# A change to a kernel

A Trainium2 kernel in raw Bass. Each change is traced through the code before it is run; then its result is given, and at the end why.

## The inputs

From the reference program:

~~~python
D_MODEL = 1024
BATCH = 1
SEQ = 512
DEPTH = 2
CHUNK = 64
MIX_WIDTH = D_MODEL
ATT_HEADS = 8
ATT_HEAD_DIM = 64
ATT_WIDTH = ATT_HEADS * ATT_HEAD_DIM
LEFT_CHUNKS = 8
BAND = (LEFT_CHUNKS + 1) * CHUNK
REL_CLIP = 256
RET_HEADS = 4
RET_HEAD_DIM = 128
RET_WIDTH = RET_HEADS * RET_HEAD_DIM
SPLIT_WIDTHS = (ATT_WIDTH, ATT_WIDTH, ATT_WIDTH, ATT_WIDTH,
                RET_WIDTH, RET_WIDTH, RET_WIDTH, RET_WIDTH)
IN_WIDTH = sum(SPLIT_WIDTHS)
EPS = 1e-6
ROPE_BASE = 10000.0
NEG_INF = -1e30
DEPTH_2 = 1
D_MIX = D_MODEL
N_MIXERS = 4
GROUP_W = D_MIX // N_MIXERS
HEAD_DIM = 64
N_HEADS_GROUP = GROUP_W // HEAD_DIM
QK_SCALE = HEAD_DIM ** -0.5
POOL_WINDOWS = (2, 4, 8, 16)
POOL_CH = GROUP_W // len(POOL_WINDOWS)
MAX_WINDOW = 16
RWKV_DECAY_LORA = 64
RWKV_A_LORA = 64
RWKV_GATE_LORA = 128
RWKV_COLS = 3 * GROUP_W + RWKV_DECAY_LORA + RWKV_A_LORA + RWKV_GATE_LORA
RWKV_GN_EPS = 64e-5
GLA_GATE_LORA = 16
GLA_GATE_TAU = 16.0
GLA_COLS = 4 * GROUP_W + GLA_GATE_LORA
def setup_inputs(seed=0):
    out = dict(first_inputs(seed))
    for name, value in second_inputs(seed + 1).items():
        if name != "x":
            out[name + "_2"] = value
    return out
def setup_inputs(seed=0):
    import zlib
    import numpy as np
    out = dict(_drawn_inputs(seed))
    spreads = {}
    factors = {'rel_bias': 6.771,
     'pool_b_2': 8.0,
     'rwkv_w2_2': 2.879,
     'rwkv_k_k_2': 15.825,
     'rwkv_ln_w_2': 2.683,
     'rwkv_ln_b_2': 29.314}
    for name, (base, spread) in spreads.items():
        noise = np.random.default_rng([zlib.crc32(name.encode()), seed]).standard_normal(out[name].shape)
        drawn = base * np.exp(spread * noise) if base else spread * noise
        out[name] = __import__('jax').numpy.asarray(drawn.astype(out[name].dtype))
    for name, factor in factors.items():
        out[name] = (out[name] * factor).astype(out[name].dtype)
    return out
~~~

## The kernel

This version passes the check below. Parts that the changes do not touch are left out, as marked.

~~~python
import itertools
import math
from contextlib import ExitStack
import concourse.bass as bass
import numpy as np
from concourse import mybir
F32 = mybir.dt.float32
F32R = mybir.dt.float32r
I32 = mybir.dt.int32
ALU = mybir.AluOpType
ACT = mybir.ActivationFunctionType
AX_X = mybir.AxisListType.X
P = 128
SEQ = 512
D = 1024
KT = D // P
TT = SEQ // P
CHUNK = 64
# ... lines 19 to 26 left out
G = 256
# ... lines 28 to 31 left out
LEVELS = (64, 32, 16, 8, 4, 2, 1)
ORDER = (32, 16, 8, 4, 2, 1, 64, 128, 256)
HALF_E = math.exp(-0.5)
# ... lines 35 to 43 left out
TIME_BEFORE = {1: 0, 2: 1, MIX_NORM: 2, 4: MIX_NORM, LAST_NORM: 4}
ATT_STEPS = [(j, q) for j in range(ATT_HEADS // 2) for q in range(TT)]
# ... lines 46 to 50 left out
OUT_STEPS = ((0, 1, 0), (0, 1, 1), (1, 1, 0), (0, 0, 0), (0, 0, 1), (1, 1, 1), (1, 0, 0), (1, 0, 1))
COLS = {}
for _name, _n in (("gain0", 8), ("gain1", 8), ("final_gain", 8), ("norm_ffn1", 8), ("norm_mix", 8),
                  ("norm_ffn2", 8), ("norm_final", 8), ("pool_b", 2), ("pool_scale", 2),
                  ("rwkv_mu", 8), ("rwkv_w0", 2), ("rwkv_a0", 2), ("rwkv_k_k", 2), ("rwkv_k_a", 2),
                  ("rwkv_r_k", 2), ("gla_b", 2), ("hgrn_norm", 2), ("gla_norm", 2), ("lb_logits", 2), ("inv_freq", 1)):
    COLS[_name] = (sum(n for _, n in COLS.values()), _n)
N_COLS = sum(n for _, n in COLS.values())
N_SHARED = 128
MIXER = {"same_head": (0, 128), "before": (128, 64), "upto": (192, 64), "pairs": (256, 7 * 128),
         "pairs_ts": (1152, 64), "restart": (1216, 512), "chunk_pairs": (1728, 6 * 64), "chunk_ident": (2112, 64)}
# ... lines 62 to 71 stand in the diff
        ("inverse by S", "Pm,Gv,W1")):
    SHARED_BY.update((_name, _sem) for _name in _names.split(","))
class Signals:
    def __init__(self, nc, ctx, known):
        self.nc, self.ctx, self.known = nc, ctx, known
        self.sems, self.count, self.at, self.bank = {}, {}, {}, {}
# ... lines 78 to 86 left out
    def of(self, name, *key):
        if self.known is None:
            return self.sem(name), 1
        name, value = self.known[(name, *key)]
        return self.sem(name), value
class Engine:
    def __init__(self, e, signals):
        self.e, self.signals, self.last, self.seen = e, signals, None, {}
    def up(self, name, *key, by=1):
        s, sem = self.signals, SHARED_BY.get(name, name)
        s.count[sem] = s.count.get(sem, 0) + by
        s.at[(name, *key)] = self.last = (sem, s.count[sem])
        return s.sem(sem), by
# ... lines 100 to 102 left out
    def before(self):
        return self.signals.sem(self.last[0]), self.last[1]
    def wait_ge(self, sem, value):
        if value > self.seen.get(sem.name, 0):
            self.seen[sem.name] = value
            self.e.wait_ge(sem, value)
# ... lines 109 to 133 left out
        self.nc, self.names, self.at, self.end = nc, names, -(-at // 32) * 32, end
    def room(self, name, *shape, dt=F32):
        self.names[name] = self.names.get(name, 0) + 1
        size = -(-int(np.prod(shape)) * 4 // 32) * 32
        assert self.at + size <= self.end, (name, self.at + size, self.end)
        h = self.nc.alloc_sbuf_tensor_at(f"sb_{name}_{self.names[name]}", [P, *shape], dt, offset=self.at)
        self.at += size
        return h[(slice(None),) * (1 + len(shape))]
X_SYNC = 3
class Memory:
# ... lines 144 to 154 left out
        self.ident = self.shared
# ... lines 156 to 171 left out
        self.banks = [ctx.enter_context(nc.psum_tensor(f"bank{i}", [P, 512], F32)) for i in range(BANKS)]
# ... lines 173 to 175 left out
        for norm, at in ((FFN_NORM[0], self.gates_at), (FFN_NORM[1], self.scores_at)):
# ... lines 177 to 209 left out
    def feed_forward(self, r):
        m = Stage()
        m.h_high, m.h_low = (r.room(part, FT, SEQ, dt=F32R) for part in ("h_high", "h_low"))
        m.gate, m.up = r.room("gate", 2, SEQ), r.room("up", 2, SEQ)
        return m
    def mixers(self, region, rotary_at, xg_at, phase_at, end):
# ... lines 216 to 222 stand in the diff
        m.y_pool = r.room("y_pool", 2, SEQ)
        m.ga = r.room("ga", SEQ)
        m.y_tok = {name: r.room(f"y_{name}", TT, G) for name in ("hgrn", "rwkv", "gla")}
        m.y_feat = {name: flat(m.y_tok[name]).rearrange("p (f t) -> p f t", f=2) for name in ("hgrn", "gla")}
        m.key_sq = flat(m.y_tok["rwkv"]).rearrange("p (f n) -> p f n", f=2)
        first_at = r.at
        m.operands = {}
        for name in ("hgrn", "gla"):
            kq, c2 = r.room(f"kq_{name}", 2, 2, SEQ), r.room(f"c_{name}", 2, SEQ)
            k2, q2 = kq[:, 0], kq[:, 1]
            m.operands[name] = (q2, k2, c2, r.room(f"v_{name}", TT, 512))
# ... lines 234 to 248 left out
        m.mixed = r.room("mixed", 8, SEQ)
        m.shifted = r.room("shifted", 2, SEQ)
        r = region(xg_at, phase_at)
        m.kkE, m.rE, m.bI, m.kI = (r.room(n, 2, SEQ) for n in ("kkE", "rE", "bI", "kI"))
        tok_at = r.at
# ... lines 254 to 259 stand in the diff
        self.scores_at = first_at
        r = region(first_at, kept_at)
        m.M_rk, m.M_rb = (r.room(n, 4, TT * P)[:, :, 0:TT * CHUNK] for n in ("M_rk", "M_rb"))
        m.W2T = r.room("W2T", TT, 2, P)
        y_at = r.at
        two = lambda room: (room[:, :, 0:TT * CHUNK], room[:, :, TT * CHUNK:2 * TT * CHUNK])
# ... lines 266 to 268 left out
        m.Gv = flat(m.y_tok["rwkv"]).rearrange("p (h n) -> p h n", h=4)
        r = region(far_at, kept_at)
        m.W1, m.offset = r.room("W1", TT, G), r.room("offset", TT, G)
        r = region(y_at, kept_at)
        m.y_high, m.y_low = (r.room(n, KT, SEQ, dt=F32R) for n in ("y_high", "y_low"))
        free_k = flat(m.kI)
        m.S, m.S1, *m.fades = (tiles(free_k[:, n * 256:(n + 1) * 256]) for n in range(4))
        m.U = flat(m.kkE).rearrange("p (a b) -> p a b", b=G)
    def columns(self, name):
        at, n = COLS[name]
        return self.cols[:, at:at + n]
    def col(self, name, i, rows=slice(0, P)):
        if name == GAINS[MID_NORM]:
            return self.mid_gain[:, i:i + 1]
        at = COLS[name][0] + i
        return self.cols[rows, at:at + 1]
    def table(self, name):
        at, n = MIXER[name]
        return self.mix.mixer[:, at:at + n]
    def pairs(self, m):
        n = LEVELS.index(m)
        return self.table("pairs")[:, n * P:(n + 1) * P]
    def chunk_pairs(self, m):
        n = LEVELS.index(m) - 1
        return self.table("chunk_pairs")[:, n * CHUNK:(n + 1) * CHUNK]
    def pair_mask(self, m, n_tiles):
        v = halves(self.pairs(m), m, True)
        return v.unsqueeze(1).to_broadcast([P, n_tiles, v.shape[1], m])
class Stage:
    pass
def flat(ap):
    return ap.rearrange("p a b -> p (a b)")
def tiles(ap):
    return ap.rearrange("p (a b) -> p a b", b=P)
def chunks(ap):
    return ap.rearrange("p (a b) -> p a b", b=CHUNK)
def rows_of(c):
    return slice(CHUNK * c, CHUNK * c + CHUNK)
def in_chunk(t):
    return slice(CHUNK * t, CHUNK * t + CHUNK)
def groups_of(ap, b):
    return ap.rearrange("p (a b) -> p a b", b=b)
def over_tiles(ap, n=TT):
    return ap.unsqueeze(1).to_broadcast([P, n, ap.shape[-1]])
def halves(ap, m, right, dims="p (n c) -> p n c"):
    v = ap.rearrange(dims, c=2 * m) if "t" not in dims else ap.rearrange(dims, t=TT, c=2 * m)
    at = slice(m, 2 * m) if right else slice(0, m)
    return v[:, :, at] if len(v.shape) == 3 else v[:, :, :, at]
def by_halves(whole, left, right, size):
    n = 2 * SEQ // (2 * size)
    both = bass.AP(left.tensor, left.offset, [list(left.ap[0]), [2 * size, n], [right.offset + size - left.offset, 2],
                                              [1, size]])
    return whole.rearrange("p (n s c) -> p n s c", s=2, c=size), both
def head_tile(h):
    return slice(64 * (h % 2), 64 * (h % 2) + 64), h // 2
def near_slot(h):
    return 2 * (h % 2) + h // 2
def blk(i):
    return slice(i * P, (i + 1) * P)
# ... lines 328 to 337 left out
def tensor_engine(e, s, mem, units):
    p, of, bank = Engine(e, s), s.of, s.bank
    banks, x = mem.banks, mem.x
    emptied, held, turn, used = [None] * BANKS, set(), [0], [0]
    def take(key, freed_by):
        i = turn[0] % BANKS
        while i in held:
            turn[0] += 1
            i = turn[0] % BANKS
        turn[0] += 1
        if emptied[i]:
            p.wait_ge(*of(*emptied[i]))
        bank[key], emptied[i] = i, freed_by
        return i
# ... lines 352 to 354 left out
        bank[key], emptied[i] = i, freed_by
        held.discard(i)
        return i
    def group(out, pairs, *signal):
        for n, (lhsT, rhs) in enumerate(pairs):
            made = e.matmul(out, lhsT, rhs, start=n == 0, stop=n == len(pairs) - 1)
        if signal:
            made.then_inc(*p.up(*signal))
# ... lines 363 to 391 left out
        two = [(key, take(key, freed_by), next_unit()) for key, freed_by in outs]
# ... lines 393 to 454 left out
    def last_norm():
        n = LAST_NORM
        i = take(("rms", n), None)
        sums = ((("squares pooled", n, KT - 2), mem.square_sum), (("square", n, KT - 1), mem.square[:, (KT - 1) % 2, :]))
        for k, (made, squares) in enumerate(sums):
# ... lines 460 to 473 left out
        for k, sums in enumerate((mem.square_sum, mem.weighed_sum)):
# ... lines 475 to 478 left out
    def mid_spread():
# ... lines 480 to 483 left out
        p.wait_ge(*of("mid scaled"))
# ... lines 485 to 490 left out
    def layer(n):
# ... lines 492 to 504 left out
        def ret_scores(pair, j):
# ... lines 506 to 508 left out
            p.wait_ge(*of("rotated", n, "rk", pair))
            for part in range(2):
                for k in range(2):
# ... lines 512 to 514 left out
                    if part:
                        made.then_inc(*p.up("ret scores", n, 2 * pair + k, j))
# ... lines 517 to 599 left out
        for step, (g, half, pair) in enumerate(OUT_STEPS):
# ... lines 601 to 607 left out
            for f in two:
                for key in range(4):
                    c = blk((f % 2) * 4 + key)
                    p.wait_ge(*(of("ret low", n, TT - 1) if half else of("att low", n, key)))
# ... lines 612 to 630 left out
        for what, f in order[first:AHEAD]:
# ... lines 632 to 635 left out
        for what, f in order[AHEAD + 1:]:
# ... lines 637 to 649 left out
    def mixers():
# ... lines 651 to 658 left out
        def gram(what, two, left, right):
            out = [take((what, h), {"AT": ("XT made", 2, h), "X": ("X made", 2, h)}.get(what, (what, h))) for h in two]
            operand = operand_of[what]
            p.wait_ge(*of(operand, two[0] // 2) if operand == "bI" else of(operand))
            for t in range(TT):
                for c in (0, 1):
                    for h, i in zip(two, out):
# ... lines 666 to 669 left out
                        if t == TT - 1 and c:
                            made.then_inc(*p.up(what + " product", h))
# ... lines 672 to 677 left out
        def linear_attention(name, fill, before_last=None):
            q2, k2, c2, v2 = m.operands[name]
            fill(0)
            p.wait_ge(*of("decay summed", name, 1))
# ... lines 682 to 689 left out
            def scores(n):
                size, x2 = ORDER[n], m.E2[n % 2]
                p.wait_ge(*of("factors", name, n))
                if size <= 64:
                    two = [take(("pairs", name, n, k), ("pairs taken", name, n, k)) for k in range(2)]
                    for g in range(2):
                        for t in range(TT):
                            for k, i in enumerate(two):
# ... lines 698 to 700 left out
                                if g and t == TT - 1:
                                    made.then_inc(*p.up("pairs", name, n, k))
                else:
                    for two in HEAD_PAIRS:
                        out = [take(("pairs", name, n, h), ("far", name, n, h)) for h in two]
                        for k in range(2):
                            for h, i in zip(two, out):
# ... lines 708 to 714 left out
                                if k:
                                    made.then_inc(*p.up("pairs", name, n, h))
# ... lines 717 to 787 left out
        linear_attention("hgrn", fill_hgrn)
# ... lines 789 to 794 left out
        def key_norms():
            i = take(("key norm",), ("key floored",))
            p.wait_ge(*of("key squares"))
            for t in range(TT):
                for f in range(2):
                    at = 4 * t + 2 * f
                    group(banks[i][:, at:at + 2], [(m.key_sq[:, f, blk(t)], mem.table("same_head")[:, 0:P:64])], "key norm")
        def turn_keys():
            for f in range(2):
                i = take(("key turned", f), ("key scaled", f))
# ... lines 805 to 815 stand in the diff
                p.wait_ge(*of("rwkv sigmoid"))
                for j in range(2):
                    group(banks[i][:, j * G:(j + 1) * G], [(m.mixed[:, 7, blk(2 * half + j)], m.lora[:, 1, :])],
                          "gate out", half)
        projections = rwkv_steps()
        def fill_gla(n):
# ... lines 822 to 824 left out
            elif n < 6:
                next(projections)
                if n == 4:
                    key_norms()
                if n in (2, 4):
                    next(projections)
                if n == 5:
# ... lines 832 to 837 stand in the diff
        inverse(m, gram, turn_values)
        p.mark("TensorE at", "recurrence")
        recurrence(m)
    def inverse(m, gram, turn_values):
        def per_chunk(key, freed_by, left, right, out):
# ... lines 843 to 847 left out
        def chunk_of(ap):
            return lambda t, c: ap[rows_of(c), in_chunk(t)]
        whole = lambda b, t, c: b[rows_of(c), in_chunk(t)]
        def turn_operands(t):
            p.wait_ge(*of("kI"))
            for name, pair in (("tokA", (m.kkE, m.kI)), ("tokB", (m.bI, m.mixed[:, 4:6, :]))):
                i = take((name, t), (name, t))
                transposes(i, [pair[n // 2][:, n % 2, blk(t)] for n in range(4)], name + " turned", t)
        def bonus_sums(half):
            i = take(("bonus", half), ("bonus", half))
            p.wait_ge(*of("bonus products"))
            for t in (0, 1):
                for f in range(2):
                    at = 4 * t + 2 * f
                    group(banks[i][:, at:at + 2],
                          [(m.sigma[:, f, blk(2 * half + t)], mem.table("same_head")[:, 0:P:64])], "bonus in", half)
        gram("AT", HEAD_PAIRS[1], m.bI, m.kkE)
        gram("X", HEAD_PAIRS[1], m.kkE, m.bI)
        def gv_product(h):
            v_cols = slice(G + h * 64, G + (h + 1) * 64)
            p.wait_ge(*of("A_ak", h))
            p.wait_ge(*of("tokB", 1))
# ... lines 870 to 923 left out
        for two in HEAD_PAIRS:
# ... lines 925 to 1038 left out
def vector_engine(e, s, mem, units):
    v, of, x = Engine(e, s), s.of, mem.x
    done, used = [0], [0]
    def bank(*key):
        return mem.banks[s.bank[key]]
    def tt(out, a, b, op, *signal):
        v.wait_ge(*v.before())
        e.tensor_tensor(out, a, b, op).then_inc(*v.up(*signal))
    def ts(out, a, s1, s2, op0, op1, *signal):
        v.wait_ge(*v.before())
        e.tensor_scalar(out, a, s1, s2, op0, op1).then_inc(*v.up(*signal))
    def stt(out, a, scalar, b, op0, op1, *signal):
        v.wait_ge(*v.before())
        e.scalar_tensor_tensor(out=out, in0=a, scalar=scalar, in1=b, op0=op0, op1=op1).then_inc(*v.up(*signal))
    def recip(out, in_, *signal):
        v.wait_ge(*v.before())
        e.reciprocal(out, in_).then_inc(*v.up(*signal))
    def reduce(out, in_, *signal):
        v.wait_ge(*v.before())
        e.tensor_reduce(out, in_, AX_X, ALU.add).then_inc(*v.up(*signal))
    def scan(out, data, *signal):
        v.wait_ge(*v.before())
        e.tensor_tensor_scan(out, mem.table("restart"), data, 0.0, ALU.mult, ALU.add).then_inc(*v.up(*signal))
    def memset(out, value, *signal):
        if v.last:
            v.wait_ge(*v.before())
# ... lines 1065 to 1079 left out
    def use(n=1):
# ... lines 1081 to 1145 left out
    def rotary_tables():
# ... lines 1147 to 1151 left out
        v.wait_ge(*v.before())
# ... lines 1153 to 1159 left out
    def layer(n):
# ... lines 1161 to 1246 left out
        def scores(j, q):
# ... lines 1248 to 1250 left out
            for k in range(2):
# ... lines 1252 to 1254 left out
                if 4 * j + q >= 2:
                    before = ATT_STEPS[4 * j + q - 2]
                    v.wait_ge(*of("turned probs", n, 2 * before[0] + k, before[1]))
                v.wait_ge(*v.before())
# ... lines 1259 to 1266 left out
        def values(j):
            v.wait_ge(*of("values", n, j, TT - 1))
            v.wait_ge(*of("inverse rows", n, j))
# ... lines 1270 to 1299 left out
        for step, (g, half, pair) in enumerate(OUT_STEPS):
# ... lines 1301 to 1311 left out
    def feed_forward(w):
# ... lines 1313 to 1326 left out
        for f in range(FT):
# ... lines 1328 to 1331 left out
            v.wait_ge(*of("gate", w, f))
# ... lines 1333 to 1343 left out
    def mixers():
# ... lines 1345 to 1354 left out
        def linear_attention(name, fill, mix, between):
# ... lines 1356 to 1380 left out
            def factors(n):
                exps, k_and_q = by_halves(flat(m.E2[n % 2]), flat(k2), flat(q2), ORDER[n])
# ... lines 1383 to 1391 left out
            def scores(n):
# ... lines 1393 to 1395 left out
                for k in range(2):
                    data = bank("pairs", name, n, k)[:, :].rearrange("p (t n c) -> p t n c", t=2 * TT, c=size)
                    near = flat(m.near[:, 2 * k:2 * k + 2, :]).rearrange("p (t n c) -> p t n c", t=2 * TT, c=2 * size)
                    v.wait_ge(*of("pairs", name, n, k))
                    v.wait_ge(*v.before())
                    e.copy_predicated(near[:, :, :, size:], mem.pair_mask(size, 2 * TT).bitcast(I32),
                                      data).then_inc(*v.up("pairs taken", name, n, k))
# ... lines 1403 to 1416 left out
            def finish():
                squares = groups_of(flat(k2 if name == "hgrn" else mem.square), G)
                v.wait_ge(*of("mixed landed", name, 1))
# ... lines 1420 to 1431 left out
                v.wait_ge(*of("gate bent", name))
# ... lines 1433 to 1465 left out
        def gla_steps():
# ... lines 1467 to 1471 left out
            for f in range(2):
                v.wait_ge(*of("gla gate", f))
                ts(c2[:, f, :], bank("gla gate", f)[:, :], mem.col("gla_b", f), 0.0, ALU.add, ALU.min, "gla low", f)
            for f in range(2):
# ... lines 1476 to 1482 left out
                if f:
                    v.wait_ge(*of("gla logs"))
                    tt(flat(c2), flat(c2), flat(v2[:, 0:2, :]), ALU.subtract, *STEP)
# ... lines 1486 to 1493 left out
        finish_hgrn = linear_attention("hgrn", fill_hgrn, lambda n: None, lambda n: None)
# ... lines 1495 to 1497 left out
        def rwkv_steps():
            for f in range(8):
# ... lines 1500 to 1507 left out
                v.wait_ge(*of("rwkv own", f))
                stt(m.mixed[:, f, 1:], shifted[:, 0:SEQ - 1], mem.col("rwkv_mu", f), m.mixed[:, f, 1:],
                    ALU.mult, ALU.add, "rwkv mixed", f)
                yield
        rr, rk, kk, eI = m.mixed[:, 0:2, :], m.mixed[:, 2:4, :], m.bI, m.rE
# ... lines 1513 to 1523 stand in the diff
                v.wait_ge(*of("key turned", f))
# ... lines 1525 to 1535 stand in the diff
            first_triangles(m, 1)
        projections = rwkv_steps()
        def fill_gla(n):
            if n < 6:
                if n < 2:
# ... lines 1541 to 1546 left out
                    next(projections)
                    if n == 4:
                        floor_norms()
                    next(projections)
            elif n == 8:
                operand_steps()
# ... lines 1553 to 1559 stand in the diff
        v.wait_ge(*of(what + " product", h))
        tt(chunks(out), chunks(bank(what, h)[:, 0:TT * CHUNK]), over_tiles(mask), ALU.mult, what, h)
    def first_triangles(m, h):
        masked("AT", m.AT[:, h, :], h, mem.table("before"))
        for name, what, ap, mask in (("XT", "AT", m.XT, mem.chunk_pairs(1)), ("X", "X", m.X, mem.table("pairs_ts"))):
            v.wait_ge(*of(what + " product", h))
            v.wait_ge(*of(name + " preset", h))
            e.copy_predicated(chunks(ap[:, h, :]), over_tiles(mask).bitcast(I32),
                              chunks(bank(what, h)[:, 0:TT * CHUNK])).then_inc(*v.up(name + " made", 2, h))
    def inverse(m, finish_gla):
        first_triangles(m, 2)
        first_triangles(m, 3)
        finishing = finish_gla()
        def operand_steps():
            rr, rk, eI = m.mixed[:, 0:2, :], m.mixed[:, 2:4, :], m.rE
# ... lines 1575 to 1578 left out
            tt(m.kI, rk, eI, ALU.mult, "kI")
            yield
            for f in range(2):
                stt(m.sigma[:, f, :], rr[:, f, :], mem.col("rwkv_r_k", f), rk[:, f, :], ALU.mult, ALU.mult,
                    "bonus products")
            yield
            tt(m.rE, rr, m.eB, ALU.mult, "rE")
# ... lines 1586 to 1594 left out
        operands = operand_steps()
        for size in (2, 4, 8, 16, 32):
            def update(what, ap, right, h):
                part = halves(ap, size, right)
                v.wait_ge(*of(what + " step", size, h))
# ... lines 1600 to 1629 left out
    def recurrence(m):
# ... lines 1631 to 1655 left out
        def finish_tile(t):
# ... lines 1657 to 1669 left out
            v.wait_ge(*of("gate ready"))
# ... lines 1671 to 1674 left out
            rounded_low(m.y_low[part], tiles(bank("turned y", "rwkv", t)[:, 0:G]), m.y_high[part], "rwkv", t)
# ... lines 1676 to 1735 left out
def scalar_engine(e, s, mem, units, t):
    a, of, x = Engine(e, s), s.of, mem.x
    done, used = [0], [0]
    def bank(*key):
        return mem.banks[s.bank[key]]
    def act(out, in_, *signal, func=ACT.Identity, scale=1.0, bias=0.0, accum=None):
        if a.last:
            a.wait_ge(*a.before())
        e.activation(out, in_, func, bias=bias, scale=scale, accum_out=accum).then_inc(*a.up(*signal))
# ... lines 1745 to 1759 left out
    def use(n=1):
# ... lines 1761 to 1775 left out
    def square(norm, f):
        before = TIME_BEFORE.get(norm)
        x_made(norm, f)
        if before is not None:
            if f == 0:
                a.wait_ge(*of("rms", before))
            elif f == 1:
                a.wait_ge(*of(squares_by(before), before, KT - 1))
            if f == 2 or before == MID_NORM:
                a.wait_ge(*of("rms spread", before))
# ... lines 1786 to 1802 left out
    def mid_root():
# ... lines 1804 to 1807 left out
        a.wait_ge(*of("mid scaled"))
# ... lines 1809 to 1832 left out
    def layer(n):
# ... lines 1834 to 1842 left out
        def product(name, pieces):
            for u in range(KT // 2):
                use()
                for piece in range(pieces):
                    if u == KT // 2 - 1 and piece == pieces - 1:
                        for i in range(TT):
                            if landed(name, i) == name + " landed by S":
                                a.wait_ge(*of(name, n))
                                a.wait_ge(*of("rms side", n))
                                act(m.tok[name][:, i, :], bank(name, n, i)[:, :], landed(name, i), n, i,
                                    scale=mem.inv_rms_t[:, i:i + 1],
# ... lines 1854 to 1876 left out
        def turn_output(i):
            part = (slice(None), slice(None), blk(i))
            a.wait_ge(*of("turned y", n, i))
# ... lines 1880 to 1896 left out
        def turn_probs(j, q):
            keys = (q + 1) * P
            for k in range(2):
                h = 2 * j + k
                a.wait_ge(*of("turned probs", n, h, q))
# ... lines 1902 to 1905 left out
        def spread_inverses(j):
            at = 144 + 8 * (j % 2)
            a.wait_ge(*of("sums inverted", n, j))
# ... lines 1909 to 1936 left out
        for j in range(4):
            a.wait_ge(*of("ag scaled", n, j))
# ... lines 1939 to 1944 left out
        for step, (g, half, pair) in enumerate(OUT_STEPS):
# ... lines 1946 to 1953 left out
    def feed_forward(w):
# ... lines 1955 to 1963 left out
        for f in range(FT):
            b = f % 2
            use(units_at(f))
            a.wait_ge(*of("gate scaled", w, f))
# ... lines 1968 to 1971 left out
    def mixers():
# ... lines 1973 to 1976 left out
        def linear_attention(name, fill):
            q2, k2, c2, v2 = m.operands[name]
            def factor(n):
# ... lines 1980 to 1982 left out
                scale = 1.0 if name == "hgrn" else 1.0 / 16
# ... lines 1984 to 1989 left out
            def scores(n):
# ... lines 1991 to 1994 left out
                for h in HEADS:
                    a.wait_ge(*of("pairs", name, n, h))
# ... lines 1997 to 2013 left out
            for f in range(2):
                a.wait_ge(*of("values", name, f))
                act(m.y_feat[name][:, f, :], bank("values", name, f)[:, :], "values landed", name, f,
                    scale=0.125 if name == "hgrn" else 1.0)
# ... lines 2018 to 2029 left out
                    act(chunks(out[:, h, :]), over_tiles(mem.table("chunk_ident")), name + " preset", h)
        def land_mixed(name):
            a.wait_ge(*of("mixed", name, 1))
# ... lines 2033 to 2035 left out
        def bend_gate(name):
            gate = m.operands[name][3][:, :, G:]
            a.wait_ge(*of(landed("v", TT - 1), name, TT - 1))
            act(gate, gate, "gate bent", name, func=ACT.Sigmoid if name == "hgrn" else ACT.Silu)
        def value_steps(name):
            for u in range(KT // 2):
                use()
                if u == KT // 2 - 1:
                    a.wait_ge(*of("v", name))
                    for i in range(TT):
                        act(m.operands[name][3][:, i, :], bank("v", name, i)[:, :], "v landed by S", name, i,
                            scale=mem.inv_rms_t[:, i:i + 1])
# ... lines 2048 to 2084 left out
        def fill_hgrn(n):
            if n == 0:
# ... lines 2087 to 2089 left out
                for f in range(2):
                    for r in (slice(0, 64), slice(64, 128)):
                        a.wait_ge(*of("pool out", f, r.start))
                        act(m.y_pool[r, f, :], bank("pool out", f, r.start)[r, :], "y pool", f, r.start,
                            scale=mem.col("pool_scale", f, r), bias=small[r, 168 + f:169 + f])
            else:
                next(values_h if n < 3 else others if n < 8 else values_g)
        finish_hgrn = linear_attention("hgrn", fill_hgrn)
        land_mixed("hgrn")
        def rwkv_steps():
            for f in range(8):
# ... lines 2101 to 2104 left out
                act(m.mixed[:, f, :], m.shifted[:, f % 2, :], "rwkv own", f, scale=small[:, 100 + f:101 + f])
                yield
        def square_keys():
            a.wait_ge(*of("rwkv mixed", 3))
            for f in range(2):
                act(m.key_sq[:, f, :], m.mixed[:, 2 + f, :], "key squares", func=ACT.Square, scale=mem.col("rwkv_k_k", f))
        def low_rank_tanh():
            a.wait_ge(*of("rwkv mixed", 6))
            act(m.mixed[0:64, 6, :], m.mixed[0:64, 6, :], "rwkv tanh", func=ACT.Tanh)
        def spread_norms():
            a.wait_ge(*of("key norm"))
            a.wait_ge(*of("key inverse"))
            act(heads(flat(m.key_sq)), small[:, 176:192].unsqueeze(2).to_broadcast([P, 16, 64]), "key spread")
# ... lines 2118 to 2127 stand in the diff
            for f in range(2):
# ... lines 2129 to 2137 stand in the diff
                act(m.g_tok[:, 2 * half:2 * half + 2, :], groups_of(bank("gate out", half)[:, :], G),
                    "g tok", half)
        projections = rwkv_steps()
        def fill_gla(n):
            if n < 2:
# ... lines 2143 to 2146 left out
            elif n < 6:
# ... lines 2148 to 2153 left out
                if n == 4:
                    bend_gate("gla")
                    act(small[:, 250:251], mem.ones[:, 0:1], *STEP, func=ACT.Exp)
                if n in (2, 4):
                    next(projections)
# ... lines 2159 to 2168 stand in the diff
    def inverse(m, finish_gla, land_mixed):
        def land_tokens(t):
            for name, out in (("tokA", m.tokA), ("tokB", m.tokB)):
                a.wait_ge(*of(name + " turned", t))
                act(out[:, t, :], bank(name, t)[:, :], name, t)
# ... lines 2174 to 2176 left out
        def land_bonus(half):
            a.wait_ge(*of("bonus in", half))
            act(mem.small[:, 112 + 8 * half:120 + 8 * half], bank("bonus", half)[:, 0:8], "bonus", half)
        for size in (2, 4, 8, 16, 32):
            def product(h):
                a.wait_ge(*of("Pm product", size, h))
                act(m.Pm[:, h, :], bank("Pm product", size, h)[:, 0:TT * CHUNK], "Pm", size, h)
            product(0)
            product(1)
            for h in HEADS:
                if h + 2 < 4:
                    product(h + 2)
                elif size == 4:
                    land_tokens(h)
                    land_bonus(h - 2)
                elif size == 8:
                    land_tokens(h - 2)
                elif size == 16:
                    if h == 2:
                        finish_gla()
# ... lines 2197 to 2207 left out
    def recurrence(m):
# ... lines 2209 to 2212 left out
        def y_high(name, first):
            for f in range(2):
                a.wait_ge(*of("turned y", name, f))
                act(m.y_high[:, first + f, :], bank("turned y", name, f)[:, :], "y high", name, f,
                    scale=mem.col(name + "_norm", f))
        def fade(c):
            for f in range(2):
                act(m.fades[c % 2][:, f, :], mem.table("same_head"), "faded", c,
                    scale=m.eB[:, f, 64 * c + 63:64 * c + 64])
# ... lines 2222 to 2234 left out
        def tile_high(i):
            part = (slice(None), slice(6, 8), blk(i))
            a.wait_ge(*of("turned y", "rwkv", i))
            act(m.y_high[part], tiles(bank("turned y", "rwkv", i)[:, 0:G]), "y high", "rwkv", i)
# ... lines 2239 to 2287 left out
def gpsimd_engine(e, s, mem, t):
    g, of = Engine(e, s), s.of
    STEP = ("GpSimdE step",)
    def tt(out, a, b, op, *signal):
        if g.last:
            g.wait_ge(*g.before())
# ... lines 2294 to 2305 left out
    def layer(n):
# ... lines 2307 to 2320 left out
        gate = m.tok["rg"]
# ... lines 2322 to 2334 left out
    def mixers():
# ... lines 2336 to 2348 left out
        for rows64, f, sums in ((slice(0, 64), 0, m.s2[:, 0]), (slice(64, 128), 0, m.s4[:, 0]),
                                (slice(0, 64), 1, m.s8), (slice(64, 128), 1, m.s16)):
# ... lines 2351 to 2354 left out
        g.wait_ge(*of("key floored"))
# ... lines 2356 to 2358 left out
    def inverse(m):
# ... lines 2360 to 2365 left out
        def gate_steps():
            bonus = mem.small[:, 112:128]
            g.wait_ge(*of("values", "gla", 1))
            for first in (2, 0):
                g.wait_ge(*of("tokB", first + 1))
                g.wait_ge(*of("bonus", 1))
# ... lines 2372 to 2381 left out
        gate = gate_steps()
# ... lines 2383 to 2405 left out
    q, of, x = Engine(e, s), s.of, mem.x
# ... lines 2407 to 2428 left out
        mem, units = Memory(nc, ctx), unit_order(t)
# ... lines 2430 to 2436 left out
def constants():
    f32 = np.float32
    shared = np.zeros((P, N_SHARED), f32)
    shared[:, 0:128] = np.eye(P)
    lin = np.linspace(0.0, 1.0, RET_DIM // 2, dtype=f32)
    inv_freq = np.tile((f32(1.0) / np.power(f32(10000.0), lin)).astype(f32), 2)
    j, i = np.arange(P)[:, None], np.arange(SEQ)[None, :]
    decays = np.zeros((P, RET_HEADS, SEQ), f32)
    for h in range(RET_HEADS):
        log_g = np.log1p(-(2.0 ** (-5.0 - h)))
        decays[:, h] = np.where(i // CHUNK >= j // CHUNK, RET_DIM ** -0.5 * np.exp(np.abs(i - j) * log_g), 0)
    r, c = np.arange(P)[:, None], np.arange(P)[None, :]
    mixer = np.zeros((P, N_MIXER), f32)
    def put(name, a):
        at, n = MIXER[name]
        mixer[:, at:at + n] = a.reshape(a.shape[0], n)
    put("same_head", (r // 64 == c // 64).astype(f32))
    row, col = r % CHUNK, np.arange(CHUNK)[None, :]
    put("before", (row < col).astype(f32))
    put("upto", (row <= col).astype(f32))
    pair = lambda m, s, t: ((s // (2 * m) == t // (2 * m)) & (s // m % 2 == 0) & (t // m % 2 == 1))
    put("pairs", np.stack([pair(m, r, c) for m in LEVELS], 1).astype(f32))
    put("pairs_ts", pair(1, col, row).astype(f32))
    put("chunk_pairs", np.stack([pair(m, row, col) for m in LEVELS[1:]], 1).astype(f32))
    put("chunk_ident", (row == col).astype(f32))
    tokens = np.arange(SEQ)
    put("restart", np.broadcast_to((tokens % CHUNK != 0).astype(f32), (P, SEQ)))
    windows = np.array([[2, 8], [4, 16]])[np.arange(P) // 64]
    count = np.minimum(tokens[None, None, :] + 1, windows[:, :, None])
    return shared, decays, mixer, (1.0 / count).astype(f32), inv_freq
def layouts(inputs):
    a = {k: np.asarray(v) for k, v in inputs.items()}
    def tiles(w, m=P):
# ... lines 2470 to 2475 left out
    out = {"xT": a["x"][0].T.reshape(KT, P, SEQ).transpose(1, 0, 2),
           "positions": np.broadcast_to(a["positions"].astype(np.int32).reshape(1, SEQ), (P, SEQ))}
    w_in = a["w_in"]
    out["w_qk"] = np.stack([tiles(w[:, 0:1024]) for w in w_in])
    out["w_tok"] = np.stack([np.stack([groups(w[:, 512 * g:512 * g + 512])[0] for g in (6, 7, 2)]) for w in w_in])
    out["w_ag"] = np.stack([tiles(w[:, 1536:2048]) for w in w_in])
    paired = np.arange(512).reshape(2, 2, 2, 64).transpose(0, 2, 1, 3).reshape(512)
    out["w_rot"] = np.stack([np.concatenate([tiles(w[:, 2048 + paired]), tiles(w[:, 2560 + paired])]) for w in w_in])
    out["w_out"] = np.stack([tiles(w).reshape(2, 2, 2, P, 2, 512).transpose(0, 4, 1, 3, 2, 5).reshape(2, 2, 2, P, UNIT)
                             for w in a["w_out"]])
    r = a["rel_bias"]
    distance = np.arange(P)[:, None] + (SEQ - P) - np.arange(SEQ)[None, :]
    strips = r[:, :, np.clip(distance, -CLIP, CLIP) + CLIP]
    out["strips"] = strips
    ffn = [(a["ffn1_w_in_2"][0], a["ffn1_w_out_2"][0]), (a["ffn2_w_in_2"][0], a["ffn2_w_out_2"][0])]
    out["w_ffn_in"] = np.stack([np.stack([tiles(w[:, :D_FF]), tiles(w[:, D_FF:])], 1)
                                .reshape(2 * FT, P, UNIT) for w, _ in ffn])
    out["w_ffn_out"] = np.stack([tiles(w) for _, w in ffn])
    out["shared"], out["decays"], out["mixer"], out["inv_count"], inv_freq = constants()
    named = {"inv_freq": inv_freq, "gain0": a["norm_gain"][0], "gain1": a["norm_gain"][1], "final_gain": a["final_gain"],
             "norm_ffn1": a["norm_ffn1_2"], "norm_mix": a["norm_mix_2"], "norm_ffn2": a["norm_ffn2_2"],
             "norm_final": a["norm_final_2"], "pool_b": a["pool_b_2"], "pool_scale": a["pool_scale_2"],
             "rwkv_mu": a["rwkv_mu_2"], "rwkv_w0": a["rwkv_w0_2"], "rwkv_a0": a["rwkv_a0_2"],
             "rwkv_k_k": a["rwkv_k_k_2"], "rwkv_k_a": a["rwkv_k_a_2"], "rwkv_r_k": a["rwkv_r_k_2"],
             "gla_b": a["gla_b_2"], "hgrn_norm": a["hgrn_norm_2"], "gla_norm": a["gla_norm_2"], "lb_logits": a["hgrn_lb_logits_2"]}
    out["cols"] = np.concatenate([named[k].reshape(n, P).T for k, (_, n) in COLS.items()], axis=1)
    w = a["w_in_2"][0]
    feature_cols = ((0, 256), (1280, 2304), (256, 512), (512, 768), (2304, 2560), (2560, 2816))
    out["w_mix_f"] = np.concatenate([tiles(w[:, lo:hi]) for lo, hi in feature_cols])
    out["w_mix_ga"] = tiles(np.pad(w[:, 3328:], ((0, 0), (0, P - 16))))[0]
    out["w_mix_tok"] = np.concatenate([groups(w[:, 768:1280]), groups(w[:, 2816:3328])])
    w = a["w_out_2"][0]
    out["w_mix_out"] = tiles(np.concatenate([w[0:512], w[768:1024]]))
# ... lines 2509 to 2515 stand in the diff
    return {k: np.ascontiguousarray(v) for k, v in out.items()}
def kernel(**inputs):
    import concourse.bacc as bacc
    from concourse.bass_utils import run_bass_kernel_spmd
    arrays = layouts(inputs)
# ... lines 2521 to 2530 left out
~~~

## The check

Each version is built for the chip and then run in the instruction-level simulator with its race detector on. The run must end, and the outputs must be finite and agree with the reference within bounds. A version can fail by a data race, a semaphore race, a deadlock, NaN or inf, wrong values, a read of memory that it has not written, or a refusal by the build. The simulator fills memory that was never written with NaN and refuses most reads of bytes that still belong to an earlier tile.

## Change 1, to the kernel above

~~~diff
--- before.py
+++ after.py
@@ -62,10 +62,10 @@
 N_MIXER = 2176
 SHARED_BY = {}
 for _sem, _names in (
-        ("rwkv operands by T", "sigma in,a gate in,gate out,key norm,key turned,bonus in,tokA turned,tokB turned"),
+        ("rwkv operands by T", "sigma in,sigma summed,a gate in,gate out,key norm,key turned,bonus in,tokA turned,tokB turned"),
         ("rwkv operands by S", "rwkv tanh,rwkv sigmoid,sigma,a gate,g tok,key squares,key spread,rwkv exps,rwkv fades,bonus,tokA,tokB,"
                                "rwkv own,X preset,XT preset"),
-        ("rwkv operands by V", "key floored,key scaled,sigma summed,bI,bonus products,kI,rE,rwkv landed,rwkv mixed"),
+        ("rwkv operands by V", "key floored,key scaled,bI,bonus products,kI,rE,rwkv landed,rwkv mixed"),
         ("inverse by T", "AT product,X product,A_ak product,Gv product,M_rk product,M_rb product,W1 product,"
                          "W2T product,X step,XT step,Pm product"),
         ("inverse by V", "X made,AT,X,XT made,A_ak,M_rk,M_rb,W2T"),
@@ -216,7 +216,7 @@
         m = self.mix = Stage()
         r = region(phase_at, end)
         m.mixer = r.room("mixer", N_MIXER)
-        m.rows = r.room("rows", 2, G)
+        m.rows = r.room("rows", 3, G)
         m.lora = r.room("lora", 2, G)
         m.gla_w2 = r.room("gla_w2", G)
         m.pool_w = r.room("pool_w", 2, 64)
@@ -254,6 +254,7 @@
         m.tokA, m.tokB = r.room("tokA", TT, 512), r.room("tokB", TT, 512)
         r = region(tok_at, phase_at)
         m.sigma, m.cum, m.a_gate, m.tmp = (r.room(n, 2, SEQ) for n in ("sigma", "cum", "a_gate", "tmp"))
+        m.sigma_tok = flat(m.sigma).rearrange("p (t g) -> p t g", g=G)
         m.eB = region(rotary_at, xg_at).room("eB", 2, SEQ)
         kept_at = end - 4 * TT * G
         m.g_tok = region(kept_at, end).room("g_tok", TT, G)
@@ -805,11 +806,27 @@
                 p.wait_ge(*of("key spread"))
                 transposes(i, [flat(m.key_sq)[:, blk(2 * t + f)] for t in range(TT)], "key turned", f)
         def low_rank_gates():
-            for what, r in (("sigma", slice(0, 64)), ("a gate", slice(64, 128))):
-                for f in range(2):
-                    i = take((what, f), (what, f))
-                    p.wait_ge(*of("rwkv tanh"))
-                    group(banks[i][:, :], [(m.lora[r, 0, blk(f)], m.mixed[r, 6, :])], what + " in", f)
+            first_row = mem.ident[:, 0:1].to_broadcast([P, P])
+            for half in range(2):
+                i = take(("sigma", half), ("sigma", half))
+                p.wait_ge(*of("rwkv tanh"))
+                for j in range(2):
+                    group(banks[i][:, j * G:(j + 1) * G],
+                          [(m.mixed[0:64, 6, blk(2 * half + j)], m.lora[0:64, 0, :]), (first_row, m.rows[:, 2, :])],
+                          "sigma in", half)
+            for f in range(2):
+                i = take(("a gate", f), ("a gate", f))
+                group(banks[i][:, :], [(m.lora[64:128, 0, blk(f)], m.mixed[64:128, 6, :])], "a gate in", f)
+        def sum_sigmas():
+            out = [take(("cum", f), ("rwkv exps", f)) for f in range(2)]
+            p.wait_ge(*of("sigma", 1))
+            for t in range(TT):
+                for f, c in ((0, 0), (1, 1), (0, 1), (1, 0)):
+                    at = P * t + CHUNK * c
+                    made = e.matmul(banks[out[f]][:, at:at + CHUNK], m.sigma_tok[rows_of(c), t, blk(f)],
+                                    mem.table("upto")[rows_of(c), :], start=True, stop=True)
+                    if t == TT - 1 and c != f:
+                        made.then_inc(*p.up("sigma summed", f))
         def output_gate():
             for half in range(2):
                 i = take(("gate out", half), ("g tok", half))
@@ -832,6 +849,8 @@
                     p.mark("xg read", MIX_NORM)
             elif n == 6:
                 low_rank_gates()
+            elif n == 7:
+                sum_sigmas()
             elif n == 9:
                 output_gate()
         linear_attention("gla", fill_gla, turn_keys)
@@ -1513,11 +1532,6 @@
         def floor_norms():
             v.wait_ge(*of("key norm"))
             ts(small[:, 176:192], bank("key norm")[:, 0:16], 1e-24, None, ALU.max, ALU.bypass, "key floored")
-        def sum_sigmas(n):
-            if n == 6:
-                for f in range(2):
-                    v.wait_ge(*of("sigma", f))
-                    scan(m.cum[:, f, :], m.sigma[:, f, :], "sigma summed", f)
         def operand_steps():
             by_chunk = lambda ap: ap.rearrange("p (n c) -> p n c", c=CHUNK)
             for f in range(2):
@@ -1525,11 +1539,11 @@
                 stt(kk[:, f, :], rk[:, f, :], mem.col("rwkv_k_k", f), bank("key turned", f)[:, :], ALU.mult, ALU.mult,
                     "key scaled", f)
                 out, keys, fades = (by_chunk(ap[:, f, :]) for ap in (m.kkE, kk, m.eB))
-                v.wait_ge(*of("rwkv fades"))
+                v.wait_ge(*of("rwkv fades", f))
                 tt(out[:, :, 1:], keys[:, :, 1:], fades[:, :, 0:CHUNK - 1], ALU.mult, *STEP)
                 ts(out[:, :, 0:1], keys[:, :, 0:1], 1.0, None, ALU.mult, ALU.bypass, *STEP)
                 v.wait_ge(*of("a gate", 1))
-                v.wait_ge(*of("rwkv exps"))
+                v.wait_ge(*of("rwkv exps", f))
                 tt(m.bI[:, f, :], kk[:, f, :], m.a_gate[:, f, :], ALU.mult, *STEP)
                 stt(m.bI[:, f, :], m.bI[:, f, :], -1.0, eI[:, f, :], ALU.mult, ALU.mult, "bI", f)
             first_triangles(m, 0)
@@ -1553,7 +1567,7 @@
         def mix_gla(n):
             if n < 6:
                 next(projections)
-        finish_gla = linear_attention("gla", fill_gla, mix_gla, sum_sigmas)
+        finish_gla = linear_attention("gla", fill_gla, mix_gla, lambda n: None)
         inverse(m, finish_gla)
         recurrence(m)
     def masked(what, out, h, mask):
@@ -2118,10 +2132,14 @@
         def sigmoids():
             a.wait_ge(*of("rwkv mixed", 7))
             a.wait_ge(*of("xg read", MIX_NORM))
-            for what, out, bias in (("sigma", m.sigma, "rwkv_w0"), ("a gate", m.a_gate, "rwkv_a0")):
-                for f in range(2):
-                    a.wait_ge(*of(what + " in", f))
-                    act(out[:, f, :], bank(what, f)[:, :], what, f, func=ACT.Sigmoid, bias=mem.col(bias, f))
+            for half in range(2):
+                a.wait_ge(*of("sigma in", half))
+                act(m.sigma_tok[:, 2 * half:2 * half + 2, :], groups_of(bank("sigma", half)[:, :], G), "sigma", half,
+                    func=ACT.Sigmoid)
+            for f in range(2):
+                a.wait_ge(*of("a gate in", f))
+                act(m.a_gate[:, f, :], bank("a gate", f)[:, :], "a gate", f, func=ACT.Sigmoid,
+                    bias=mem.col("rwkv_a0", f))
             act(m.mixed[:, 7, :], m.mixed[:, 7, :], "rwkv sigmoid", func=ACT.Sigmoid)
         def key_gains():
             a.wait_ge(*of("keys kept"))
@@ -2129,9 +2147,10 @@
                 act(m.tmp[:, f, :], m.a_gate[:, f, :], "key gain", f, scale=mem.col("rwkv_k_a", f),
                     bias=small[:, 108 + f:109 + f])
         def raise_decays():
-            a.wait_ge(*of("sigma summed", 1))
-            act(m.eB, m.cum, "rwkv fades", func=ACT.Exp, scale=-HALF_E)
-            act(m.rE, m.cum, "rwkv exps", func=ACT.Exp, scale=HALF_E)
+            for f in range(2):
+                a.wait_ge(*of("sigma summed", f))
+                act(m.eB[:, f, :], bank("cum", f)[:, :], "rwkv fades", f, func=ACT.Exp, scale=-HALF_E)
+                act(m.rE[:, f, :], bank("cum", f)[:, :], "rwkv exps", f, func=ACT.Exp, scale=HALF_E)
         def land_gate():
             for half in range(2):
                 a.wait_ge(*of("gate out", half))
@@ -2159,10 +2178,10 @@
             elif n == 6:
                 sigmoids()
             elif n == 7:
-                key_gains()
                 raise_decays()
             elif n == 9:
                 land_gate()
+                key_gains()
         finish_gla = linear_attention("gla", fill_gla)
         inverse(m, finish_gla, land_mixed)
         recurrence(m)
@@ -2509,7 +2528,7 @@
     out["w_mix_out_rwkv"] = tiles(w[512:768], 512).reshape(2, P, 2, 4, P).transpose(
         0, 1, 3, 2, 4).reshape(2, P, UNIT)
     out["rows"] = np.stack([np.broadcast_to(a[k][0], (P, G)) for k in
-                            ("rwkv_ln_w_2", "rwkv_ln_b_2")], axis=1)
+                            ("rwkv_ln_w_2", "rwkv_ln_b_2", "rwkv_w0_2")], axis=1)
     out["lora"] = np.stack([np.concatenate([a["rwkv_w2_2"][0], a["rwkv_a2_2"][0]]), a["rwkv_g2_2"][0]], 1)
     out["gla_w2"] = a["gla_w2_2"][0]
     out["pool_w"] = a["pool_w_2"][0].reshape(2, P, 64).transpose(1, 0, 2)
~~~

### Trace

1. Hunks in order.
 - `SHARED_BY`: "sigma summed" moves from the V list to the T list.
 - `m.rows`: 2 to 3 rows of G=256, plus 1024 bytes per partition.
 - `m.sigma_tok`: a (t g) view of `m.sigma`.
 - TensorE `low_rank_gates`: sigma becomes token-major in two banks keyed by half, with a bias matmul; the a gate is kept.
 - New TensorE `sum_sigmas`: two "cum" banks, signal "sigma summed", called at n == 7.
 - VectorE: the scan version of `sum_sigmas` is removed; waits on "rwkv fades" and "rwkv exps" get key f.
 - VectorE: the last argument of gla's `linear_attention` becomes a no-op.
 - ScalarE `sigmoids`: sigma per half with no bias.
 - ScalarE `raise_decays`: per f, reading PSUM.
 - ScalarE `key_gains`: moves from n == 7 to n == 9, after `land_gate`.
 - `layouts`: a third entry in `rows`, "rwkv_w0_2".

2. Shared semaphore. "sigma summed" is now raised through `p.up("sigma summed", f)` on a matmul, so its single raiser is TensorE. The Trainium skill says matmuls start and complete in program order, so counts on "rwkv operands by T" rise in order. For "sigma in", `group` is called for j=0 and j=1 with the same key. `s.at` keeps the later count, so `of("sigma in", half)` means both halves of the bank are written. Two increments are issued and two are counted.

3. Is the sigma matmul right in shape and meaning? Trip half=0, j=0: lhsT `m.mixed[0:64, 6, blk(0)]` is [64,128] and rhs `m.lora[0:64, 0, :]` is [64,256], so the output is [128 tokens, 256]. The second matmul has lhsT `mem.ident[:, 0:1].to_broadcast([P, P])`, [128,128] with step 0, and rhs `m.rows[:, 2, :]`, [128,256]. Column 0 of the identity is 1 at partition 0 only, so each token row gains rows[0], which is w0. Trip half=1, j=1 uses blk(3) and columns 256:512. A later `start` at j=1 clears the bank's bits, but the j=0 group is already finished and nothing more is added to it. Both operands are SBUF reads, and a step of zero lies in the free dimension, not in dim 0. The dtype of `mem.shared` is in left-out lines.

4. Do row tiles collide in those banks? The K=64 matmul uses rows 0–63 and the bias matmul uses rows 0–127. They share a row group, so they do not run as two independent row tiles. The a gate matmuls on rows 64–127 go to other banks through `take`. No collision here.

5. Landing sigma. `act(m.sigma_tok[:, 2 * half:2 * half + 2, :], groups_of(bank("sigma", half)[:, :], G), ...)` moves [128,2,256] to [128,2,256]. Flat offsets 512·half to 512·half+511 of 1024 are covered, so both halves fill `m.sigma`. The bias is already inside, so `bias=0.0` is correct. `a.wait_ge(*of("xg read", MIX_NORM))` still stands ahead of the write.

6. `sum_sigmas` by hand. It waits for "sigma" 1, which follows "sigma" 0 on ScalarE. At t=0:
 - f0,c0 reads partitions 0–63 and writes bank A columns 0–63.
 - f1,c1 reads partitions 64–127 and writes bank B columns 64–127.
 - f0,c1 writes A 64–127.
 - f1,c0 writes B 0–63.

 At t=3, columns start at 384 and 448, so each bank's 512 columns are all written. `upto` holds row <= col with row = r % 64, so the product is the inclusive sum within a chunk, which the removed scan with `restart` also gave. The output has features on partitions, as `m.cum` had.

7. Could two row tiles write one bank at once? The skill warns that this raises a collision. Neighbours are A(row 0), B(row 64), A(row 64), B(row 0), then A(row 0) of the next t. Adjacent matmuls on different row tiles always target different banks. Adjacent matmuls on the same row tile run in turn. Two writes to one bank have another matmul between them that shares a row tile with one of them. The interleaved order `((0, 0), (1, 1), (0, 1), (1, 0))` closes this.

8. Are signals on the last writes? At t == 3 with `c != f`, the signalled ones are (0,1) and (1,0), the final matmul of each bank. ScalarE may read A while (1,0) still writes B; the banks differ. Bank release is `("rwkv exps", f)`, which follows "rwkv fades" f on ScalarE because `act` waits on `a.before()`, so both reads are done.

9. Who may overwrite `m.sigma` while TensorE reads it? The later writer is VectorE: `stt(m.sigma[:, f, :], ... "bonus products")` in `inverse`. Before it, `operand_steps` waits on `of("rwkv exps", f)` for f=0 and 1. Those activations followed "sigma summed" 0 and 1, and hence the completed matmuls. The old same-engine order is replaced by a real chain. `tokA` overlays sigma and cum, and it lands later still, at sizes 4 and 8.

10. VectorE's keyed waits. For f=0 it needs `eB[:, 0]` (fades 0), `a_gate` (a gate 1) and `rE[:, 0]` (exps 0). For f=1 the keys are 1. Each slice is read after its own write. The later `m.rE` overwrite follows both. An unkeyed wait elsewhere would be an unknown name; none is printed.

11. Does moving `key_gains` break anything? Its wait on "keys kept" no longer precedes `raise_decays`. The activation reads `small[:, 108 + f:109 + f]` as bias, and its output is `m.tmp`; `eB` and `rE` do not appear in it. The `rE` region is guarded by "xg read" at n == 6. The reader of `m.tmp` stands in left-out lines 1575–1578; "key gain" keeps its key f, and that read lies in `inverse`, after ScalarE's n == 9. `a_gate` is unchanged until `tokB` lands on the same ScalarE queue.

12. Does S waiting on T at n == 7 make a cycle? TensorE's fill 7 needs "sigma" 1 from ScalarE's fill 6, which needs "sigma in" and "a gate in" from TensorE's fill 6. These alternate without a loop. The bank takes rest on older pair or sigma releases. The interleave of fills and scores is left out, but VectorE has lost a wait here, not gained one.

13. `m.rows` has a new, earlier reader on TensorE. Its load and TensorE's waits are left out; the mixer tables and `lora` in the same region are also read by TensorE, and how `rows` is signalled is not printed. Host shape: `a["rwkv_w0_2"][0]` broadcasts to (128,256), and the stack gives (128,3,256). The region's total cannot be formed from the printed lines.

14. Weighing. No printed line shows a wrong value, a missing wait or an illegal operand. The remaining risks are the unseen `rows` load wait, the 1 KiB growth, and the zero-step stationary operand. The riskiest new access with a visible closure is TensorE's read of `m.sigma` ahead of VectorE's overwrite, closed by `v.wait_ge(*of("rwkv exps", f))`. The forecast is that the version should pass.

Verdict before the run: it passes the check (chance of passing: 77 in 100).

### Result

The version failed with a data race.

~~~text
PsumBankConflict: PSUM bank conflict (core 0): PE WRITE(bank4) and the earlier PE WRITE(bank4) both use PSUM bank 4, partitions 0-31, and nothing orders them: the earlier instruction is PE instruction #5111 and engine PE is only synchronized with PE instructions through #5092. PSUM collision: two Tensor Engine matmuls from different row tiles (stationary operands at SBUF partitions 0 and 64, tiling mode 64x128) write the same PSUM bank quadrant (partitions 0-127 and 0-127) without ordering. The PE array runs different row tiles of one tiling mode concurrently; on trn2 this is NRT error 1004 (PSUM_COLLISION) at 4 or more fp32 columns per matmul and silently wrong sums at 1-2 columns.
Prior Instruction I-6012 :  PE Matmult wait:S[rwkv_operands_by_S]>=14 out=[dt.float32@bank4_set:[[512, 128], [1, 64]]] in=[dt.float32@sb_mixer_1_120_set+192:[[2176, 64], [1, 64]], dt.float32@sb_sigma_1_155_set:[[1024, 64], [1, 128]]] start_tensor_calc=True stop_tensor_calc=True tile_size=(64, 128) tile_position=(0, 0) 
Current Instruction I-6014 :  PE Matmult out=[dt.float32@bank4_set+64:[[512, 128], [1, 64]]] in=[dt.float32@sb_mixer_1_120_set+139456:[[2176, 64], [1, 64]], dt.float32@sb_sigma_1_155_set+65536:[[1024, 64], [1, 128]]] start_tensor_calc=True stop_tensor_calc=True tile_size=(64, 128) tile_position=(64, 0) 
~~~

## Trying a fix

Step 7 of the trace calls the interleaving safe, and the message refutes it. Each "cum" bank is keyed by f, so chunk 0 (SBUF partition 0) and chunk 1 (partition 64) both write it. At t=0 the order is (0,0), (1,1), (0,1), (1,0). I-6012 writes bank4 columns 0-63 from tile_position (0, 0). Two matmuls later, I-6014 writes columns 64-127 from (64, 0). Disjoint columns do not help, since a collision goes by bank and quadrant, and a matmul in between is no wait: different row tiles run concurrently. The other bank has the same pattern. A repair must give each row tile its own bank. Keying the banks by c does that without semaphore waits inside the loop; the readers and VectorE's waits must then follow chunks instead of f.

~~~diff
--- before.py
+++ after.py
@@ -819,13 +819,13 @@
                 group(banks[i][:, :], [(m.lora[64:128, 0, blk(f)], m.mixed[64:128, 6, :])], "a gate in", f)
         def sum_sigmas():
-            out = [take(("cum", f), ("rwkv exps", f)) for f in range(2)]
+            out = [take(("cum", c), ("rwkv exps", c)) for c in range(2)]
             p.wait_ge(*of("sigma", 1))
             for t in range(TT):
-                for f, c in ((0, 0), (1, 1), (0, 1), (1, 0)):
-                    at = P * t + CHUNK * c
-                    made = e.matmul(banks[out[f]][:, at:at + CHUNK], m.sigma_tok[rows_of(c), t, blk(f)],
+                for f, c in ((0, 0), (0, 1), (1, 0), (1, 1)):
+                    at = CHUNK * (TT * f + t)
+                    made = e.matmul(banks[out[c]][:, at:at + CHUNK], m.sigma_tok[rows_of(c), t, blk(f)],
                                     mem.table("upto")[rows_of(c), :], start=True, stop=True)
-                    if t == TT - 1 and c != f:
-                        made.then_inc(*p.up("sigma summed", f))
+                    if t == TT - 1 and f:
+                        made.then_inc(*p.up("sigma summed", c))
         def output_gate():
             for half in range(2):
@@ -1540,9 +1540,9 @@
                     "key scaled", f)
                 out, keys, fades = (by_chunk(ap[:, f, :]) for ap in (m.kkE, kk, m.eB))
-                v.wait_ge(*of("rwkv fades", f))
+                v.wait_ge(*of("rwkv fades", 1))
                 tt(out[:, :, 1:], keys[:, :, 1:], fades[:, :, 0:CHUNK - 1], ALU.mult, *STEP)
                 ts(out[:, :, 0:1], keys[:, :, 0:1], 1.0, None, ALU.mult, ALU.bypass, *STEP)
                 v.wait_ge(*of("a gate", 1))
-                v.wait_ge(*of("rwkv exps", f))
+                v.wait_ge(*of("rwkv exps", 1))
                 tt(m.bI[:, f, :], kk[:, f, :], m.a_gate[:, f, :], ALU.mult, *STEP)
                 stt(m.bI[:, f, :], m.bI[:, f, :], -1.0, eI[:, f, :], ALU.mult, ALU.mult, "bI", f)
@@ -2148,8 +2148,9 @@
                     bias=small[:, 108 + f:109 + f])
         def raise_decays():
-            for f in range(2):
-                a.wait_ge(*of("sigma summed", f))
-                act(m.eB[:, f, :], bank("cum", f)[:, :], "rwkv fades", f, func=ACT.Exp, scale=-HALF_E)
-                act(m.rE[:, f, :], bank("cum", f)[:, :], "rwkv exps", f, func=ACT.Exp, scale=HALF_E)
+            for c in range(2):
+                a.wait_ge(*of("sigma summed", c))
+                sums = chunks(bank("cum", c)[:, :])
+                act(halves(flat(m.eB), CHUNK, c == 1), sums, "rwkv fades", c, func=ACT.Exp, scale=-HALF_E)
+                act(halves(flat(m.rE), CHUNK, c == 1), sums, "rwkv exps", c, func=ACT.Exp, scale=HALF_E)
         def land_gate():
             for half in range(2):
~~~

Each bank now receives one row tile's eight 64-column products, filling 512 columns in the order f, t. `halves(flat(...), CHUNK, ...)` offers the matching eight 64-column blocks, so the sums return to their tokens. Both VectorE waits name chunk 1, whose activations follow chunk 0's. Semaphore counts, bank count and SBUF space stay as they were. The risk is a fault hidden behind the first one, such as the moved `key_gains` or an unseen reader; that seems small. Chance of passing: 86 in 100.

The patched version passed the check.

The run confirms the cause and the cure, although the patched version was not run on a chip. Each "cum" bank now has one row tile, and the sums stay on TensorE. What goes is the change's per-f start: VectorE's f=0 work now waits for both chunks' activations. "A repair must give each row tile its own bank" is too strong: a wait between the tiles, or one full-height contraction over a block-diagonal table, would serve too.

## Why change 1 failed

By the PSUM page of the Trainium skill, different row tiles may not write one bank at the same time, and software must order them; disjoint columns are no defence.

Before the change no matmul made these sums. VectorE's `scan` took each f from SBUF to SBUF, and `low_rank_gates` took separate banks for its products from partitions 0–63 and 64–127.

The trace in hindsight. Step 7 went wrong. It found the right hazard and bank order, then closed it with "Two writes to one bank have another matmul between them that shares a row tile with one of them." That sentence holds, but the conclusion "The interleaved order `((0, 0), (1, 1), (0, 1), (1, 0))` closes this" is false. Sharing a tile with one is not enough: the matmul between must start only after the first write is done, and the second write only after that matmul is done. (1,1) is free to run beside (0,0), so queueing (0,1) behind (1,1) says nothing about (0,0).

Step 2 rightly cites matmuls starting and completing in program order for the signals, but that order does not rule out overlap: as the message says, different row tiles of one tiling mode run concurrently. Step 14 ranked three lesser risks and left the row tiles out. Its sentence "No printed line shows a wrong value, a missing wait or an illegal operand" is false too, because the loop tuple and `rows_of(c)` print the unordered pair. The trace named no fault.

To carry over. When a change writes one PSUM bank and quadrant from matmuls in different row tiles of one tiling mode, require a real ordering between the row tiles, a bank for each row tile, or one full-height contraction; an intervening matmul on the later tile orders nothing against the earlier one.
